# A change to a kernel

A Trainium2 kernel in raw Bass. Each change is traced through the code before it is run; then its result is given, and at the end why.

## The inputs

From the reference program:

~~~python
D_MODEL = 1024
BATCH = 1
SEQ = 256
DEPTH = 2
GRID_W = 64
CTX_LEN = 256
HEAD_DIM = 64
ROPE_BASE = 10000.0
EPS = 1e-6
NEG_INF = -1e30
ATTN_SCALE = HEAD_DIM ** -0.5
Q_BLOCK = 128
CHUNK = 128
A_GROUPS = 4
A_GROUP_DIM = 128
A_WIDTH = A_GROUPS * A_GROUP_DIM
B_HEADS = 4
B_QK_WIDTH = 2 * B_HEADS * HEAD_DIM
B_V_DIM = 2 * HEAD_DIM
B_V_WIDTH = B_HEADS * B_V_DIM
KV_START = 2 * A_WIDTH + B_QK_WIDTH
EVEN_IN = 2 * A_WIDTH + 2 * B_QK_WIDTH + B_V_WIDTH
EVEN_OUT = A_WIDTH + B_V_WIDTH
C_HEADS = 16
C_KV_HEADS = 4
C_GROUP = C_HEADS // C_KV_HEADS
WINDOW = 128
C_Q_WIDTH = C_HEADS * HEAD_DIM
C_KV_WIDTH = C_KV_HEADS * HEAD_DIM
C_IN = C_Q_WIDTH + 2 * C_KV_WIDTH
FFN_HIDDEN = ((8 * D_MODEL + 3 * 256 - 1) // (3 * 256)) * 256
N_EVEN = (DEPTH + 1) // 2
N_ODD = DEPTH // 2
CHUNK_2 = 64
SWA_HEADS = 8
SWA_KV_HEADS = 2
SWA_GROUP = SWA_HEADS // SWA_KV_HEADS
SWA_WINDOW = 128
SWA_WIN_CHUNKS = (SWA_WINDOW + CHUNK_2 - 1) // CHUNK_2
RWKV_HEADS = 4
RWKV_W_RANK = 64
def setup_inputs(seed=0):
    out = dict(first_inputs(seed))
    for name, value in second_inputs(seed + 1).items():
        if name != "x":
            out[name + "_2"] = value
    return out
def setup_inputs(seed=0):
    import zlib
    import numpy as np
    out = dict(_drawn_inputs(seed))
    spreads = {}
    factors = {'norm1_g': 4.962,
     'norm2_g': 4.889,
     'sgu_b': 2.839,
     'diff_lq1': 8.0,
     'diff_lk1': 2.965,
     'diff_lq2': 2.913,
     'diff_subln_g': 6.918,
     'odd_sink': 8.0,
     'swa_sinks_2': 8.0,
     'rwkv_w_up_2': 4.546,
     'rwkv_a0_2': 8.0,
     'rwkv_k_k_2': 6.424,
     'rwkv_k_a_2': 4.824,
     'rwkv_gn_g_2': 5.117,
     'rwkv_gn_b_2': 8.0,
     'gate_bias_2': 4.828,
     'router_b_2': 5.618}
    for name, (base, spread) in spreads.items():
        noise = np.random.default_rng([zlib.crc32(name.encode()), seed]).standard_normal(out[name].shape)
        drawn = base * np.exp(spread * noise) if base else spread * noise
        out[name] = __import__('jax').numpy.asarray(drawn.astype(out[name].dtype))
    for name, factor in factors.items():
        out[name] = (out[name] * factor).astype(out[name].dtype)
    return out
~~~

## The kernel

This version passes the check below. Parts that the changes do not touch are left out, as marked.

~~~python
from contextlib import ExitStack
import numpy as np
import concourse.bass as bass
from concourse import mybir
F32 = mybir.dt.float32
F32R = mybir.dt.float32r
U32 = mybir.dt.uint32
ALU = mybir.AluOpType
ACT = mybir.ActivationFunctionType
AX_X = mybir.AxisListType.X
P = 128
D = 1024
KD = D // P
T = 256
TC = 256
TT = T + TC
HD = 64
SCALE = HD ** -0.5
FH = 11
HID = 2 * FH * P
EXPERTS = 8
CHUNK = 4
RING = 11
SPLIT = 6
AHEAD = 4
# ... lines 26 to 30 left out
UNITS_FFN = 2 * FH + KD
# ... lines 32 to 57 left out
def constants():
# ... lines 59 to 67 left out
    half = j % 32 < 16
# ... lines 69 to 105 left out
def stream_plan():
    blocks, starts, projections = [], [], []
# ... lines 108 to 110 left out
    def tiles(name, idx, cols, k=KD, row=0, width=P):
        for c in cols:
            for kk in range(k):
                blocks.append((name, idx, row + kk * P, c, width))
    def wide(name, idx, col, n):
        for kk in range(KD):
# ... lines 117 to 119 left out
        for kk in range(k0, k0 + n):
            for c in range(CHUNK):
                blocks.append(("ada_w", (layer,), kk * P, (CHUNK * group + c) * P, P))
    def ffn(w_up, w_gate_col, w_val, w_val_idx, w_val_col, w_down, idx, didx, row, ada=None):
        pad()
        starts.append(len(blocks) // CHUNK)
        for f in range(FH):
            tiles(w_up, idx, [w_gate_col + f * P])
            tiles(w_val, w_val_idx, [w_val_col + f * P])
# ... lines 129 to 131 left out
        for j in range(KD):
            tiles(w_down, didx, [j * P], FH, row)
# ... lines 134 to 144 stand in the diff
    projections.append(len(blocks) // CHUNK)
    tiles("odd_w_qkv", (0,), [j * P for j in range(10)])
    wide("odd_w_qkv", (0,), 1280, 2)
    tiles("odd_w_out", (0,), [j * P for j in range(KD)])
    for half in range(2):
        ffn("ffn_w_in", half * FH * P, "ffn_w_in", (1,), HID + half * FH * P, "ffn_w_out", (1,), (1,), half * FH * P)
# ... lines 151 to 155 left out
        for kk in range(KD):
# ... lines 157 to 159 left out
        for kk in range(KD):
# ... lines 161 to 177 left out
def build(nc, stream, params, consts, xin, out):
    rounds = stream.shape[0] // RING
    with ExitStack() as ctx:
        def sb(name, *shape, dt=F32):
            return ctx.enter_context(nc.sbuf_tensor(name, [P, *shape], dt))
        def sem(name):
            return ctx.enter_context(nc.semaphore(name))
        ring = sb("ring", RING, CHUNK * P)
        WH, WL = sb("WH", SPLIT, CHUNK * P, dt=F32R), sb("WL", SPLIT, CHUNK * P, dt=F32R)
        X = sb("X", KD, TT)
# ... lines 188 to 190 left out
        mod = sb("mod", 2, 48, 2)
# ... lines 192 to 194 left out
        with ExitStack() as feed_forward:
            def ffb(name, *shape, dt=F32):
                return feed_forward.enter_context(nc.sbuf_tensor(name, [P, *shape], dt))
            AH, AL = ffb("AH", KD, TT, dt=F32R), ffb("AL", KD, TT, dt=F32R)
            HH, HL = ffb("HH", FH, TT, dt=F32R), ffb("HL", FH, TT, dt=F32R)
            SQF, RSF = ffb("SQF", KD, TT), ffb("RSF", TT)
            TMP = ffb("TMP", 2, TT)
# ... lines 202 to 214 stand in the diff
            return par[:, lo + a:(hi if b is None else lo + b)]
        def cn(name, a=0, b=None):
            lo, hi = CO[name]
            return con[:, lo + a:(hi if b is None else lo + b)]
# ... lines 219 to 232 left out
        SQM = view(18432 - 4096, KD, TT)
# ... lines 234 to 245 left out
        lam = small(60, 8)
        cs = small(70, 16)
        Q0, K0, U0, VG, VV = (view(2048 * n, 4, TT) for n in range(5))
        CAT0 = view(10240, KD, TT)
        VT = view(14336, 4, TT)
# ... lines 251 to 255 left out
        Q1, K1, KD1, V1 = view(0, KD, T), view(2048, 2, TT), view(3072, 4, TT), view(5120, 4, T)
# ... lines 257 to 287 left out
        w_loaded = [sem(f"w_loaded{i}") for i in range(RING)]
        w_taken = sem("w_taken")
        cond_in, first_in, x_in, tables_in = sem("cond_in"), sem("first_in"), sem("x_in"), sem("tables_in")
        a_lo = sem("a_lo")
        gemm_done, gemm_free = sem("gemm_done"), sem("gemm_free")
        w_hi, split_begun = sem("w_hi"), sem("split_begun")
        h_hi, h_lo = sem("h_hi"), sem("h_lo")
        a_hi = sem("a_hi")
        act_tmp, cw_done = sem("act_tmp"), sem("cw_done")
        silu_c = sem("silu_c")
        ada_row, ada_copied = sem("ada_row"), sem("ada_copied")
        ada_done, mod_ready = sem("ada_done"), sem("mod_ready")
        n_sq, n_mm, n_root, n_x, n_a = sem("norm_sq"), sem("norm_mm"), sem("norm_root"), sem("norm_x"), sem("norm_a")
        n_mean, n_c = sem("norm_mean"), sem("norm_centred")
        dve_chain, act_chain = sem("dve_chain"), sem("act_chain")
        at_s, at_m, at_e, at_n = sem("att_scores"), sem("att_max"), sem("att_exp"), sem("att_normed")
        at_t, at_tv, at_o, at_out = sem("att_turned"), sem("att_turned_copy"), sem("att_pv"), sem("att_out")
# ... lines 305 to 311 stand in the diff
        rw_var, rw_vroot = sem("rw_var"), sem("rw_vroot")
        top_v, top_e = sem("top_v"), sem("top_e")
        out_done = sem("out_done")
        def keys(kap, n0, n1):
            return lambda base, h: kap(h)[base:base + HD, n0:n1]
        def unit(q, k, nk, mask, sink, vals, dst, last=True, bias=None):
# ... lines 318 to 326 stand in the diff
                            b = s * HD
                            us.append(unit(Q0[b:b + HD, h, q0:q0 + P], K0[b:b + HD, h, k0:TT], TT - k0, None, None,
                                           [VV[:, t, h * P:(h + 1) * P] for t in range(2 * half, 4)],
                                           CAT0[:, 4 + h, q0:q0 + P], last=s == 1))
# ... lines 331 to 378 left out
        def _(sp):
            first_par, first_con = slice(0, FIRST_PAR), slice(0, FIRST_CON)
            sp.dma_start(par[:, first_par], params[:, first_par]).then_inc(cond_in, 16)
            for s in range(RING):
# ... lines 383 to 385 left out
                if s == 7:
                    sp.dma_start(X[:, :, :], xin).then_inc(x_in, 16)
# ... lines 388 to 390 left out
            sp.dma_start(par[:, FIRST_PAR:], params[:, FIRST_PAR:]).then_inc(tables_in, 16)
            sp.dma_start(con[:, FIRST_CON:], consts[:, FIRST_CON:]).then_inc(tables_in, 16)
# ... lines 393 to 397 left out
            sp.dma_start(out, X[:, :, 0:T]).then_inc(out_done, 16)
            sp.wait_ge(out_done, 16)
        @block.tensor
        def _(pe):
# ... lines 402 to 404 left out
            def weight(n, signal=True):
                slot, c = (n // CHUNK) % RING, n % CHUNK
                if c == 0:
                    pe.wait_ge(w_loaded[slot], 16 * (n // CHUNK // RING + 1))
# ... lines 409 to 418 left out
            def unit_begin():
                u = st["u"]
                if u >= BANKS:
                    pe.wait_ge(gemm_free, val(u - BANKS + 1, UNITS_FFN))
                st["u"] += 1
                return bank[u % BANKS]
            def tile(rhs, k, tt, m=P):
                b = unit_begin()
                for kk in range(k):
                    w = weight(st["n"])
                    mm(b[0:m, 0:tt], w[:, 0:m], rhs(kk), kk == 0, kk == k - 1, kk == k - 1)
                    st["n"] += 1
            def split_tile(o, hi, lo, k, fresh=False):
                for kk in range(k):
                    if fresh:
                        pe.wait_ge(a_lo, st["alo"] + kk + 1)
                    n, s = st["n"], st["s"]
                    c = slice(n % CHUNK * P, (n % CHUNK + 1) * P)
                    first = n % CHUNK == 0
                    if first:
                        pe.wait_ge(w_taken, val(n // CHUNK + 1, PART_CHUNKS))
                    wh, wl = (W[:, s % SPLIT, c][:, 0:o.shape[0]] for W in (WH, WL))
                    ins = pe.matmul(o, wh, hi(kk), start=kk == 0, stop=False)
                    if first:
                        ins.then_inc(split_begun, 1)
                    pe.matmul(o, wh, lo(kk), start=False, stop=False)
                    ins = pe.matmul(o, wl, hi(kk), start=False, stop=kk == k - 1)
                    st["n"] += 1
                    st["s"] += n % CHUNK == CHUNK - 1
                ins.then_inc(gemm_done, 1)
# ... lines 449 to 452 left out
            def split_tok_tiles(tiles, n):
                units = [unit_begin()[:, 0:n * P] for _ in range(tiles)]
                for kk in range(KD):
                    at, s = st["n"] % CHUNK * P, st["s"]
                    first = at == 0
                    if first:
                        pe.wait_ge(w_taken, st["n"] // CHUNK + 1)
                    wh, wl = (W[:, s % SPLIT, at:at + n * P] for W in (WH, WL))
                    for t, o in enumerate(units):
                        tok = slice(t * P, (t + 1) * P)
# ... lines 463 to 484 left out
            def split_rows(k0, n):
                for kk in range(k0, k0 + n):
                    pe.wait_ge(w_taken, st["n"] // CHUNK + 1)
# ... lines 488 to 512 left out
            def dup_unit(lhs, rhs, tt):
                b = unit_begin()
                mm(b[:, 0:tt], lhs, rhs, True, True, True)
            def norm(ni, tt, layer_norm=False):
                SQ = SQN(ni)
                if layer_norm:
                    pe.wait_ge(gemm_free, st["u"])
                    for j in range(KD):
                        ins = pe.matmul(MEAN[:, 0:tt], cn("mean_d"), X[:, j, 0:tt], start=j == 0, stop=j == KD - 1)
                    ins.then_inc(n_mean, 1)
                for j in range(KD):
                    pe.wait_ge(n_sq, KD * ni + j + 1)
                    ins = pe.matmul(NORM[:, 0:tt], cn("mean_d"), SQ[:, j, 0:tt], start=j == 0, stop=j == KD - 1)
                ins.then_inc(n_mm, 1)
            def attention(us, extra=None):
                gs, ng = groups(us)
                a0, g0 = st["a"], st["g"]
                for s in range(len(us) + 3):
# ... lines 531 to 554 left out
                    if s >= 3 and us[s - 3]["last"]:
                        u, g = us[s - 3], gs[s - 3]
                        pe.wait_ge(at_tv, g0 + g + 1)
                        if g >= 2:
                            pe.wait_ge(at_out, g0 + g - 1)
# ... lines 560 to 566 left out
                pe.wait_ge(at_out, st["g"])
# ... lines 568 to 592 left out
            def ffn(count, tt):
# ... lines 594 to 600 left out
                st["n"], st["u"], st["s"] = n0 + count * PART_CHUNKS * CHUNK, u0 + count * UNITS_FFN, s0 + count * PART_CHUNKS
                st["h"] += count * FH
            pe.wait_ge(silu_c, 1)
            pe.wait_ge(first_in, 16)
            for g in range(4):
# ... lines 606 to 621 stand in the diff
                for g in range(4):
                    mm(b[:, g * P:(g + 1) * P], VG[:, t, g * P:(g + 1) * P], pr("sgu_w", g * P, (g + 1) * P),
                       True, True, g == 3)
            ready_wait()
            def ada_step(s):
# ... lines 627 to 641 stand in the diff
                ffn_part(TT, st["u"], ada=part)
                st["h"] += FH
                if part == 0:
                    st["alo"] += KD
            norm(2, TT)
            u_q = st["u"]
# ... lines 648 to 650 left out
            for j in range(10):
                t = Q1[:, j, :] if j < 8 else K1[:, j - 8, 0:T]
                pe.wait_ge(gemm_free, u_q + j + 1)
# ... lines 654 to 667 left out
            for l in range(2):
# ... lines 669 to 688 left out
                pe.wait_ge(gemm_free, st["u"])
# ... lines 690 to 712 left out
                for m in range(8):
                    b0, cp, j = m // 4 * HD, m // 2 % 2, m % 2
                    tok = slice(cp * P, (cp + 1) * P)
# ... lines 716 to 719 left out
                for par in range(2):
                    b = unit_begin()
                    for h in range(4):
                        b0, cp, j = par * HD, h // 2, h % 2
                        tok = slice(cp * P, (cp + 1) * P)
# ... lines 725 to 819 left out
        def _(act):
            st = dict(u=0, a=0, g=0, tmp=0, s=0, h=0, ada=0, p=0, used=[0, 0], i=None)
            SQ = SQM
            def f(o, i, fn, **kw):
                return nc.scalar.activation(o, i, fn, **kw)
            def copy_rows(row):
                act.wait_ge(ada_row, st["ada"] + 1)
                f(row[0:2, :], ROWS[0:2, :], ACT.Copy).then_inc(ada_copied, 1)
                st["ada"] += 1
            def norm(ni, tt, src, dst, scale, shift, eps, split=False, rows=0, ahead=None):
                SQ, RS = SQN(ni), RSN(ni)
                for j in range(KD):
                    if ni >= 5:
                        act.wait_ge(n_c, KD * (ni - 5) + j + 1)
                    f(SQ[:, j, 0:tt], src[:, j, 0:tt], ACT.Square).then_inc(n_sq, 1)
                for _ in range(rows):
                    copy_rows(ROWM)
                if ahead is not None:
                    st["c"] = 0
                    high_parts(ahead, AHEAD)
                act.wait_ge(n_mm, ni + 1)
                f(RS[:, 0:tt], NORM[:, 0:tt], ACT.Sqrt, bias=eps).then_inc(n_root, 1)
                for j in range(KD):
                    act.wait_ge(n_x, KD * ni + j + 1)
                    for s in range(tt // T):
                        d = dst[:, j, s * T:(s + 1) * T]
                        if split:
                            ins = f(split[:, j, s * T:(s + 1) * T], SQ[:, j, s * T:(s + 1) * T], ACT.Identity,
                                    bias=shift(j, s))
                        elif shift is None:
                            ins = f(d, d, ACT.Copy, scale=scale(j, s))
                        else:
                            ins = f(d, d, ACT.Identity, scale=scale(j, s), bias=shift(j, s))
                    ins.then_inc(n_a, 1)
            def attention(us, rows=False):
                gs, ng = groups(us)
                a0, g0 = st["a"], st["g"]
                for s in range(len(us) + 2):
# ... lines 858 to 871 left out
                    if s >= 2 and us[s - 2]["last"]:
                        u, g = us[s - 2], gs[s - 2]
                        act.wait_ge(at_t, g0 + g + 1)
                        if g >= 2:
                            act.wait_ge(at_o, g0 + g - 1)
# ... lines 877 to 884 stand in the diff
                for i, j in PAIRS[st["p"]:st["p"] + n]:
                    c = st["u"]
                    act.wait_ge(gemm_done, c + 1)
                    if st["p"] >= 2:
                        act.wait_ge(gemm_free, st["used"][st["p"] % 2])
                    f(GATE[:, st["p"] % 2, :], bank[c % BANKS][:, 0:T], ACT.Sigmoid,
                      bias=pr(f"gate_b_{l}", i * KD + j, i * KD + j + 1)).then_inc(act_tmp, 1)
# ... lines 892 to 895 left out
            def high_parts(c0, upto):
                while st["c"] < upto:
                    c, s = c0 + st["c"], st["s"] + st["c"]
                    act.wait_ge(w_loaded[c % RING], val(16 * (c // RING + 1), 16 * PART_CHUNKS // RING))
                    if s >= SPLIT:
                        act.wait_ge(split_begun, val(s - SPLIT + 2, PART_CHUNKS))
                    f(WH[:, s % SPLIT, :], ring[:, c % RING, :], ACT.Copy).then_inc(w_hi, 1)
                    st["c"] += 1
            def ffn_part(c0, tt, ada, kept=False):
# ... lines 905 to 907 left out
                for q in range(FH):
# ... lines 909 to 912 left out
                    act.wait_ge(gemm_done, val(u + 1, UNITS_FFN))
                    if st["h"] + q >= 2:
                        act.wait_ge(h_lo, val(st["h"] + q - 1, FH))
                    f(TMP[:, q % 2, 0:tt], bank[u % BANKS][:, 0:tt], ACT.Silu).then_inc(act_tmp, 1)
                    high_parts(c0, gate_chunks(q, ada) + 2 + AHEAD)
                    act.wait_ge(gemm_free, val(u + 2, UNITS_FFN))
                    f(HH[:, q, 0:tt], TMP[:, q % 2, 0:tt], ACT.Copy).then_inc(h_hi, 1)
# ... lines 920 to 923 left out
            def ffn(k, count, tt, ada=False):
                c0, u0 = FFN_START[k], st["u"]
# ... lines 926 to 942 left out
            f(cs, pr("cvec"), ACT.Silu).then_inc(silu_c, 1)
            act.wait_ge(silu_c, 1)
            f(csH[:, :], cs, ACT.Copy).then_inc(a_hi, 1)
            norm_mod = lambda l, n: (lambda j, s: modg[:, 2 * l + n, j, s:s + 1])
# ... lines 947 to 959 stand in the diff
            act.wait_ge(v_var, 1)
            f(VRS, VRS, ACT.Sqrt, bias=pr("eps6")).then_inc(v_root, 1)
            act.wait_ge(lam_sum, 1)
# ... lines 963 to 981 stand in the diff
            attention(units_odd())
            st["u"] += KD
            act.wait_ge(gemm_free, st["u"])
# ... lines 985 to 996 stand in the diff
                f(FC[0:4, 3, :], FC[0:4, 2, :], ACT.Exp).then_inc(fox_e, 1)
                act.wait_ge(fox_e, l + 1)
                f(FC[0:4, 3, :], FC[0:4, 3, :], ACT.Ln, bias=1.0).then_inc(fox_ln, 1)
# ... lines 1000 to 1020 left out
                f(KNORM, KNORM, ACT.Sqrt).then_inc(rw_kroot, 1)
# ... lines 1022 to 1030 left out
                f(YS, YS, ACT.Sqrt, bias=pr("epsgn")).then_inc(rw_vroot, 1)
# ... lines 1032 to 1035 left out
                for j in range(KD):
                    act.wait_ge(n_a, KD * (5 + 2 * l) + j + 1)
                    f(AH[:, j, 0:T], X[:, j, 0:T], ACT.Copy).then_inc(a_hi, 1)
                if l == 1:
                    act.wait_ge(top_v, 1)
                    f(EE[:, 0:2], EE[:, 0:2], ACT.Exp).then_inc(top_e, 1)
# ... lines 1042 to 1048 stand in the diff
            st = dict(u=0, a=0, g=0, tmp=0, chain=0, s=0, h=0, p=0, i=None)
            SQ = SQM
            def link(ins):
                st["chain"] += 1
                ins.then_inc(dve_chain, 1)
                dve.wait_ge(dve_chain, st["chain"])
            def take():
                dve.wait_ge(gemm_done, st["u"] + 1)
                st["u"] += 1
                return bank[(st["u"] - 1) % BANKS]
            def free(ins):
                ins.then_inc(gemm_free, 1)
            def settled_but_last():
                dve.wait_ge(gemm_free, st["u"] - 1)
            def settled():
                dve.wait_ge(gemm_free, st["u"])
            marks = {}
            def mark(semaphore):
                n, slot = marks.get(semaphore.name, (0, len(marks)))
                if n:
                    dve.wait_ge(semaphore, n)
                marks[semaphore.name] = (n + 1, slot)
                V.memset(small(140 + slot, 1), 0.0).then_inc(semaphore, 1)
            def go():
                mark(ready)
            def copy_units(dsts, m=P):
                for d in dsts:
                    free(V.tensor_copy(d, take()[0:d.shape[0], 0:d.shape[1]]))
            def norm(ni, tt, src, dst, split=None, ahead=None):
                SQ, RS = SQN(ni), RSN(ni)
                if ni >= 5:
                    dve.wait_ge(n_mean, ni - 4)
                    for j in range(KD):
                        V.tensor_tensor(src[:, j, 0:tt], src[:, j, 0:tt], MEAN[:, 0:tt], ALU.subtract).then_inc(n_c, 1)
                if ahead is not None:
                    st["c"] = 0
                    low_parts(ahead, AHEAD)
                dve.wait_ge(n_root, ni + 1)
                link(V.reciprocal(RS[:, 0:tt], RS[:, 0:tt]))
                if ni >= 5:
                    dve.wait_ge(n_c, KD * (ni - 4))
                for j in range(KD):
                    if split:
                        for s in range(tt // T):
                            cols = slice(s * T, (s + 1) * T)
                            ins = V.scalar_tensor_tensor(SQ[:, j, cols], src[:, j, cols], split[0](j, s), RS[:, cols],
                                                         ALU.mult, ALU.mult)
                    else:
                        ins = V.tensor_tensor(dst[:, j, 0:tt], src[:, j, 0:tt], RS[:, 0:tt], ALU.mult)
                    ins.then_inc(n_x, 1)
                if split:
                    gain, shift, high, low = split
                    for j in range(KD):
                        dve.wait_ge(n_a, KD * ni + j + 1)
                        for s in range(tt // T):
                            cols = slice(s * T, (s + 1) * T)
                            ins = V.scalar_tensor_tensor(low[:, j, cols], SQ[:, j, cols], shift(j, s),
                                                         high[:, j, cols].bitcast(F32), ALU.add, ALU.subtract)
                        ins.then_inc(a_lo, 1)
            def projections(k, outs):
# ... lines 1109 to 1118 stand in the diff
                    dve.wait_ge(a_hi, n0 + j + 1)
                    V.tensor_tensor(low[:, j, 0:T], X[:, j, 0:T], high[:, j, 0:T].bitcast(F32),
                                    ALU.subtract).then_inc(a_lo, 1)
            def tok(dsts, chunks):
                return [(d, chunks if i == 0 else 0, None) for i, d in enumerate(dsts)]
            def rope(q, j):
                b = take()[:, 0:T]
                dve.wait_ge(gemm_free, st["u"] - 1)
# ... lines 1127 to 1136 stand in the diff
                        b = bank[s % 2][:, 0:u["nk"]]
                        dve.wait_ge(at_s, a + 1)
                        if s >= 2:
# ... lines 1140 to 1165 left out
                    if s >= 4 and us[s - 4]["last"]:
# ... lines 1167 to 1169 left out
                        V.tensor_copy(u["dst"], bank[4 + g % 2][b0:b0 + m, 0:P]).then_inc(at_out, 1)
# ... lines 1171 to 1174 left out
            def pairs(n):
                for i, j in PAIRS[st["p"]:st["p"] + n]:
# ... lines 1177 to 1185 left out
                    else:
                        free(V.tensor_tensor(PROD[:, k, :], b, GATE[:, k, :], ALU.mult))
                        dve.wait_ge(gemm_free, st["u"] - 1)
                        free(V.tensor_tensor(ACC[:, j, :], ACC[:, j, :], PROD[:, k, :], ALU.add))
                    st["p"] += 1
            def low_parts(c0, upto):
                while st["c"] < upto:
                    c, s = c0 + st["c"], st["s"] + st["c"]
                    dve.wait_ge(w_hi, val(s + 1, PART_CHUNKS))
                    V.tensor_tensor(WL[:, s % SPLIT, :], ring[:, c % RING, :], WH[:, s % SPLIT, :].bitcast(F32),
                                    ALU.subtract).then_inc(w_taken, 1)
                    st["c"] += 1
            def hidden_low(q, tt):
                dve.wait_ge(h_hi, val(st["h"] + q + 1, FH))
                V.tensor_tensor(HL[:, q, 0:tt], TMP[:, q % 2, 0:tt], HH[:, q, 0:tt].bitcast(F32), ALU.subtract).then_inc(h_lo, 1)
            def ffn_part(c0, tt, gate, ada, experts, kept=False):
# ... lines 1202 to 1204 left out
                for q in range(FH):
                    u = u0 + 2 * q + 1
                    low_parts(c0, gate_chunks(q, ada) + 2 + AHEAD)
                    dve.wait_ge(gemm_done, val(u + 1, UNITS_FFN))
# ... lines 1209 to 1218 left out
                for j in range(KD):
                    u = u0 + 2 * FH + j
                    low_parts(c0, min(part_chunks(ada), gate_chunks(FH, ada) - 2 + -(-FH * (j + 1) // CHUNK) + AHEAD))
                    dve.wait_ge(gemm_done, val(u + 1, UNITS_FFN))
                    dve.wait_ge(gemm_free, val(u - UNITS_FFN + 1, UNITS_FFN))
                    residual(j, bank[u % BANKS], tt, gate)
            def ffn(k, count, tt, gate, ada=False, experts=False):
                c0, u0 = FFN_START[k], st["u"]
# ... lines 1227 to 1235 left out
                with dve.Fori(0, count) as i:
                    st["i"] = i
                    ffn_part(c0, tt, gate, False, experts)
                st["i"] = None
                st["u"] = u0 + count * UNITS_FFN
                st["s"] += count * PART_CHUNKS
# ... lines 1242 to 1247 stand in the diff
                        ins = V.tensor_tensor(X[:, j, cols], X[:, j, cols], b[:, cols], ALU.add)
# ... lines 1249 to 1255 stand in the diff
                bias = pr(f"ada_b{l}", lo, hi).unsqueeze(2).broadcast_to([P, hi - lo, 2])
                link(V.tensor_tensor(mod[:, l, lo:hi, :], src, bias, ALU.add))
            def gains(l, n, name):
                g = pr(f"{name}{l}").unsqueeze(2).broadcast_to([P, KD, 2])
                return V.scalar_tensor_tensor(modg[:, 2 * l + n, :, :], mod[:, l, 24 * n + 8:24 * n + 16, :], 1.0, g,
                                              ALU.add, ALU.mult)
            dve.wait_ge(a_hi, 1)
            link(V.tensor_tensor(csL[:, :], cs, csH[:, :].bitcast(F32), ALU.subtract))
            dve.wait_ge(ada_done, 1)
            modulation(0, 0, 16)
# ... lines 1266 to 1287 stand in the diff
                                   lam[:, 1:2]).then_inc(lam_sum, 1)
            dve.wait_ge(v_root, 1)
            link(V.reciprocal(VRS, VRS))
            for t in range(4):
                for g in range(4):
                    n = 4 * t + g
                    ins = V.tensor_scalar(VG[:, t, g * P:(g + 1) * P], VT[:, t, g * P:(g + 1) * P], MV2[:, n, 0:1],
                                          VRS[:, n:n + 1], ALU.subtract, ALU.mult)
            ins.then_inc(v_normed, 1)
            dve.wait_ge(lam_exp, 1)
# ... lines 1298 to 1303 stand in the diff
                link(V.tensor_tensor(CAT0[:, 0:4, t * P:(t + 1) * P], b, sgub, ALU.add))
                free(V.tensor_tensor(CAT0[:, 0:4, t * P:(t + 1) * P], CAT0[:, 0:4, t * P:(t + 1) * P],
                                     U0[:, :, t * P:(t + 1) * P], ALU.mult))
            settled()
            go()
            attention(units_even(), diff=True)
# ... lines 1310 to 1324 stand in the diff
            ffn(0, 2, TT, lambda j, s: mod[:, 0, 40 + j, s:s + 1], ada=True)
            dve.wait_ge(ada_done, 3)
            modulation(1, 0, 48)
            link(gains(1, 0, "n1g"))
# ... lines 1329 to 1336 stand in the diff
            for j in range(10):
                rope(Q1[:, j, :] if j < 8 else K1[:, j - 8, 0:T], j)
            settled()
            go()
            copy_units([KD1[:, kv, :] for kv in range(4)])
# ... lines 1342 to 1345 left out
            for j in range(KD):
                residual(j, take(), T, lambda j, s: mod[:, 1, 16 + j, s:s + 1])
            settled()
            norm(3, T, X, A, (lambda j, s: modg[:, 3, j, s:s + 1], lambda j, s: mod[:, 1, 24 + j, s:s + 1], AH, AL))
# ... lines 1350 to 1361 stand in the diff
                link(V.tensor_scalar(nsink[:, 0:8], pr(f"sinks_{l}"), -1.0, None, ALU.mult))
                settled()
# ... lines 1364 to 1401 left out
                dve.wait_ge(at_out, st["g"])
# ... lines 1403 to 1422 left out
                V.tensor_tensor(EX, CC, LWV, ALU.subtract).then_inc(rw_c, 1)
# ... lines 1424 to 1548 left out
                if l == 1:
# ... lines 1550 to 1570 left out
                    copy_units([CWR[0:8, :]])
                    settled()
                    go()
# ... lines 1574 to 1580 stand in the diff
                go()
                assert st["u"] == UB[l]["ffn"], (st["u"], UB)
                if l == 1:
# ... lines 1584 to 1592 stand in the diff
        u += 23 + 6 + 4
        out[l] = {"index": u}
        u += 8 + 2 * FILLED
# ... lines 1596 to 1598 left out
        if l:
            u += 2 + 1 + EXPERTS
        out[l]["ffn"] = u
# ... lines 1602 to 1607 stand in the diff
    return gate_chunks(FH, ada) - 2 + FH * KD // CHUNK
UB = _unit_bases()
PART_CHUNKS = part_chunks(False)
FFN_START, PROJ_START = stream_plan()[1:]
def kernel(**inputs):
# ... lines 1613 to 1636 left out
    def cols(v):
# ... lines 1638 to 1677 left out
~~~

## The check

Each version is built for the chip and then run in the instruction-level simulator with its race detector on. The run must end, and the outputs must be finite and agree with the reference within bounds. A version can fail by a data race, a semaphore race, a deadlock, NaN or inf, wrong values, a read of memory that it has not written, or a refusal by the build. The simulator fills memory that was never written with NaN and refuses most reads of bytes that still belong to an earlier tile.

## Change 1, to the kernel above

~~~diff
--- before.py
+++ after.py
@@ -134,11 +134,12 @@
     for g in range(4):
         ada_rows(0, g, 0, KD)
     projections.append(len(blocks) // CHUNK)
-    tiles("even_w_in", (0,), [j * P for j in (*range(4), *range(8, 16))])
+    tiles("even_w_in", (0,), [j * P for j in (*range(8, 16), *range(4))])
     wide("even_w_in", (0,), 512, 4)
     wide("even_w_in", (0,), 2048, 4)
     for g in range(4, 12):
         ada_rows(0, g, 0, KD)
+    projections.append(len(blocks) // CHUNK)
     tiles("even_w_out", (0,), [j * P for j in range(KD)])
     for half in range(2):
         ffn("ffn_w_in", half * FH * P, "ffn_w_in", (0,), HID + half * FH * P, "ffn_w_out", (0,), (0,), half * FH * P, half)
@@ -202,13 +203,17 @@
             ROWF = ffb("ROWF", CHUNK * P)
         with ExitStack() as projecting:
             PH = projecting.enter_context(nc.sbuf_tensor("PH", [P, KD, TT], F32R))
-            projecting.enter_context(nc.sbuf_tensor("gap", [P, 10240], F32))
+            projecting.enter_context(nc.sbuf_tensor("gap0", [P, 4096], F32))
+            CL = projecting.enter_context(nc.sbuf_tensor("CL", [P, KD, TT], F32R))
+            projecting.enter_context(nc.sbuf_tensor("gap1", [P, 2048], F32))
             PL = projecting.enter_context(nc.sbuf_tensor("PL", [P, KD, TT], F32R))
         A = sb("A", KD, TT)
         S = sb("S", SCR)
         bank = [ctx.enter_context(nc.psum_tensor(f"bank{i}", [P, 512], F32)) for i in range(8)]
         NORM, ADA = bank[6], bank[7]
         ROWS = bank[6]
+        def DIFF(n):
+            return bank[7][:, 96:96 + T] if n < 6 else bank[n - 6][:, 0:T]
         MEAN = bank[7]
         def pr(name, a=0, b=None):
             lo, hi = PO[name]
@@ -305,7 +310,8 @@
         lam_sum, lam_exp = sem("lam_sum"), sem("lam_exp")
         gelu_v, v_var, v_root, v_normed = sem("gelu_v"), sem("v_var"), sem("v_root"), sem("v_normed")
         ready = sem("ready")
-        diff_sq, diff_var, diff_root = sem("diff_sq"), sem("diff_var"), sem("diff_root")
+        diff_sq, diff_mean, diff_root = sem("diff_sq"), sem("diff_mean"), sem("diff_root")
+        diff_normed = sem("diff_normed")
         fox_pre, fox_e, fox_ln = sem("fox_pre"), sem("fox_exp"), sem("fox_log")
         rw_shift, rw_low, rw_pre, rw_sig = sem("rw_shift"), sem("rw_low"), sem("rw_pre"), sem("rw_sig")
         rw_c, rw_exp, rw_ks, rw_kroot = sem("rw_c"), sem("rw_exp"), sem("rw_ks"), sem("rw_kroot")
@@ -318,9 +324,9 @@
             return dict(q=q, k=k, nk=nk, mask=mask, sink=sink, vals=vals, dst=dst, last=last, bias=bias)
         def units_even():
             us = []
-            for half in range(2):
-                k0 = half * T
-                for h in range(4):
+            for h in range(4):
+                for half in range(2):
+                    k0 = half * T
                     for qt in range(2):
                         q0 = half * T + qt * P
                         for s in range(2):
@@ -606,16 +612,14 @@
                 ada_rows(0, KD)
                 ada_turn(ROWM, done=g == 3)
             norm(0, TT)
+            pe.wait_ge(tables_in, 32)
             for j in range(12):
                 projection(TT, fresh=j == 0)
+                if 0 <= j - 2 < 8:
+                    pe.wait_ge(gemm_free, tile_unit(j - 2) + 1)
+                    dup_unit(cn("rot"), (Q0 if j - 2 < 4 else K0)[:, (j - 2) % 4, 0:T], T)
             split_tok_tiles(4, 4)
             split_tok_tiles(4, 4)
-            pe.wait_ge(tables_in, 32)
-            u_q = 4
-            for j in range(8):
-                t = (Q0 if j < 4 else K0)[:, j % 4, 0:T]
-                pe.wait_ge(gemm_free, u_q + j + 1)
-                dup_unit(cn("rot"), t, T)
             pe.wait_ge(v_normed, 1)
             for t in range(4):
                 b = unit_begin()
@@ -627,15 +631,21 @@
                 if s and s % 4 == 0:
                     ada_turn(ROWM)
                 ada_rows(2 * (s % 4), 2)
+                if s % 4 == 1 and s >= 9:
+                    diff_square_mean((s - 9) // 4)
+            def diff_square_mean(n):
+                pe.wait_ge(diff_sq, n + 1)
+                if 0 < n < 6:
+                    pe.wait_ge(diff_root, n)
+                pe.matmul(DIFF(n), cn("mean_e"), SQM[:, n // 2, n % 2 * T:(n % 2 + 1) * T],
+                          start=True, stop=True).then_inc(diff_mean, 1)
             attention(units_even(), ada_step)
             ada_turn(ROWM, done=True)
-            SQ = SQM
-            for h in range(4):
-                pe.wait_ge(diff_sq, h + 1)
-                dup_unit(cn("mean_e"), SQ[:, h, :], TT)
+            for n in (6, 7):
+                diff_square_mean(n)
             ready_wait()
             for j in range(KD):
-                tile(lambda kk: CAT0[:, kk, :], KD, TT)
+                split_tile(unit_begin()[:, :], lambda kk: PH[:, kk, :], lambda kk: CL[:, kk, :], KD)
             norm(1, TT)
             skip_to_chunk()
             for part in range(2):
@@ -877,8 +887,31 @@
                         f(ET[:, g % 2, 0:u["nk"]], bank[2 + g % 2][:, 0:u["nk"]], ACT.Copy).then_inc(at_tv, 1)
                     if rows and 1 <= s <= len(us) and s % 4 == 0:
                         copy_rows(ROWM)
+                    if rows and s < len(us):
+                        if s == 3:
+                            f(PH[:, 0:4, :], CAT0[:, 0:4, :], ACT.Copy).then_inc(a_hi, 1)
+                        if s % 4 == 0 and s >= 8:
+                            diff_square((s - 8) // 4)
+                        if s % 4 == 2 and s >= 10:
+                            diff_sqrt((s - 10) // 4)
+                        if s % 4 == 0 and s >= 12:
+                            diff_high((s - 12) // 4)
                 st["a"] += len(us)
                 st["g"] += ng
+            def diff_part(n):
+                return n // 2, slice(n % 2 * T, (n % 2 + 1) * T)
+            def diff_square(n):
+                h, cols = diff_part(n)
+                act.wait_ge(at_out, 2 * (n + 1))
+                f(SQM[:, h, cols], CAT0[:, 4 + h, cols], ACT.Square).then_inc(diff_sq, 1)
+            def diff_sqrt(n):
+                h, cols = diff_part(n)
+                act.wait_ge(diff_mean, n + 1)
+                f(SQM[:, 4 + h, cols], DIFF(n), ACT.Sqrt, bias=pr("eps6")).then_inc(diff_root, 1)
+            def diff_high(n):
+                h, cols = diff_part(n)
+                act.wait_ge(diff_normed, n + 1)
+                f(PH[:, 4 + h, cols], CAT0[:, 4 + h, cols], ACT.Copy).then_inc(a_hi, 1)
             def val(x, per):
                 return x if st["i"] is None else st["i"] * per + x
             def gates(l, n):
@@ -947,13 +980,13 @@
             norm_sh = lambda l, n: (lambda j, s: mod[:, l, 24 * n + j, s:s + 1])
             act.wait_ge(x_in, 16)
             norm(0, TT, X, A, None, norm_sh(0, 0), pr("eps6"), split=PH, rows=4, ahead=PROJ_START[0])
-            high_parts(PROJ_START[0], 16)
+            high_parts(PROJ_START[0], 30)
             for j in range(4):
-                act.wait_ge(gemm_free, j + 1)
+                act.wait_ge(gemm_free, tile_unit(8 + j) + 1)
                 f(U0[:, j, :], U0[:, j, :], ACT.Gelu)
             high_parts(PROJ_START[0], 36)
             for t in range(4):
-                act.wait_ge(gemm_free, 12 + t + 1)
+                act.wait_ge(gemm_free, 20 + t + 1)
                 f(VT[:, t, :], VT[:, t, :], ACT.Gelu).then_inc(gelu_v, 1)
             high_parts(PROJ_START[0], 40)
             st["s"] += 40
@@ -963,19 +996,23 @@
             f(lam[:, 2:4], lam[:, 0:2], ACT.Exp).then_inc(lam_exp, 1)
             st["u"] = 20
             attention(units_even(), rows=True)
-            for h in range(4):
-                act.wait_ge(at_out, 8 + 2 * (h + 1))
-                f(SQ[:, h, :], CAT0[:, 4 + h, :], ACT.Square).then_inc(diff_sq, 1)
-            act.wait_ge(diff_var, 1)
-            f(SQ[:, 4:8, :], SQ[:, 4:8, :], ACT.Sqrt, bias=pr("eps6")).then_inc(diff_root, 1)
-            act.wait_ge(gemm_free, 20 + 8 + 4 + 4 + 8)
+            st["c"] = 0
+            high_parts(PROJ_START[1], AHEAD)
+            for n in (6, 7):
+                diff_square(n)
+                diff_sqrt(n)
+                diff_high(n - 1)
+            diff_high(7)
+            high_parts(PROJ_START[1], 16)
+            st["s"] += 16
+            act.wait_ge(gemm_free, 20 + 8 + 4 + 8)
             norm(1, TT, X, A, None, norm_sh(0, 1), pr("eps6"), split=AH, ahead=FFN_START[0])
-            st["u"] = 44
+            st["u"] = 40
             ffn(0, 2, TT, ada=True)
             act.wait_ge(gemm_free, st["u"])
             act.wait_ge(mod_ready, 1)
-            norm(2, TT, X, A, None, norm_sh(1, 0), pr("eps6"), split=PH, ahead=PROJ_START[1])
-            high_parts(PROJ_START[1], 24)
+            norm(2, TT, X, A, None, norm_sh(1, 0), pr("eps6"), split=PH, ahead=PROJ_START[2])
+            high_parts(PROJ_START[2], 24)
             st["s"] += 24
             st["u"] += 10 + 4 + 10 + 4
             SINK = lambda h: pr("odd_sink", h, h + 1)
@@ -985,12 +1022,12 @@
             norm(3, T, X, A, None, norm_sh(1, 1), pr("eps6"), split=AH)
             ffn(2, 2, T)
             act.wait_ge(gemm_free, st["u"])
-            norm(4, T, X, X, lambda j, s: pr("final_g", j, j + 1), None, pr("eps6"), ahead=PROJ_START[2])
+            norm(4, T, X, X, lambda j, s: pr("final_g", j, j + 1), None, pr("eps6"), ahead=PROJ_START[3])
             for l in range(2):
                 for j in range(KD):
                     act.wait_ge(n_a, KD * (4 + 2 * l) + j + 1)
                     f(PH[:, j, 0:T], X[:, j, 0:T], ACT.Copy).then_inc(a_hi, 1)
-                high_parts(PROJ_START[2 + l], 54)
+                high_parts(PROJ_START[3 + l], 54)
                 st["s"] += 54
                 SINK = lambda h: pr(f"sinks_{l}", h, h + 1)
                 act.wait_ge(fox_pre, l + 1)
@@ -1042,7 +1079,7 @@
                 st["u"] = UB[l]["ffn"]
                 ffn(4 + 2 * l, 2 if l == 0 else EXPERTS, T)
                 norm(6 + 2 * l, T, X, X, lambda j, s: pr(f"ln2g_{l}", j, j + 1),
-                     lambda j, s: pr(f"ln2b_{l}", j, j + 1), pr("eps5"), ahead=PROJ_START[3] if l == 0 else None)
+                     lambda j, s: pr(f"ln2b_{l}", j, j + 1), pr("eps5"), ahead=PROJ_START[4] if l == 0 else None)
         @block.vector
         def _(dve):
             V = nc.vector
@@ -1109,10 +1146,10 @@
                 c0, end, total = PROJ_START[k], 0, sum(x[1] for x in outs)
                 for d, chunks, put in outs:
                     end += chunks
-                    low_parts(c0, int(min(total, -(-end // 1) + AHEAD)))
+                    low_parts(c0, min(total, end + AHEAD))
                     b = take()[0:d.shape[0], 0:d.shape[1]]
                     free(V.tensor_copy(d, b) if put is None else put(d, b))
-                st["s"] += int(total)
+                st["s"] += total
             def input_low(low, n0):
                 high = PH if low is PL else AH
                 for j in range(KD):
@@ -1127,10 +1164,28 @@
                 link(V.tensor_tensor(RT1[:, 0, :], b, cn("sin"), ALU.mult))
                 link(V.tensor_tensor(RT1[:, 1, :], q, cn("cos"), ALU.mult))
                 free(V.tensor_tensor(q, RT1[:, 0, :], RT1[:, 1, :], ALU.add))
+            def diff_norm(n):
+                h, cols = n // 2, slice(n % 2 * T, (n % 2 + 1) * T)
+                dve.wait_ge(diff_root, n + 1)
+                link(V.reciprocal(SQM[:, 4 + h, cols], SQM[:, 4 + h, cols]))
+                V.scalar_tensor_tensor(CAT0[:, 4 + h, cols], CAT0[:, 4 + h, cols], lam[:, 6:7], SQM[:, 4 + h, cols],
+                                       ALU.mult, ALU.mult).then_inc(diff_normed, 1)
+            def diff_low(n):
+                h, cols = n // 2, slice(n % 2 * T, (n % 2 + 1) * T)
+                dve.wait_ge(a_hi, 2 + n + 1)
+                V.tensor_tensor(CL[:, 4 + h, cols], CAT0[:, 4 + h, cols], PH[:, 4 + h, cols].bitcast(F32), ALU.subtract)
             def attention(us, diff=False):
                 gs, ng = groups(us)
                 a0, g0 = st["a"], st["g"]
                 for s in range(len(us) + 4):
+                    if diff and s < len(us):
+                        if s == 6:
+                            dve.wait_ge(a_hi, 2)
+                            V.tensor_tensor(CL[:, 0:4, :], CAT0[:, 0:4, :], PH[:, 0:4, :].bitcast(F32), ALU.subtract)
+                        if s % 4 == 3 and s >= 11:
+                            diff_norm((s - 11) // 4)
+                        if s % 4 == 1 and s >= 13:
+                            diff_low((s - 13) // 4)
                     if s < len(us):
                         u, a = us[s], a0 + s
                         c = slice(a % 4, a % 4 + 1)
@@ -1242,6 +1297,8 @@
                 st["h"] += count * FH
                 st["tmp"] += count * FH
             def residual(j, b, tt, gate):
+                free(residual_parts(j, b, tt, gate))
+            def residual_parts(j, b, tt, gate):
                 for s in range(tt // T):
                     cols = slice(s * T, (s + 1) * T)
                     if gate is None:
@@ -1249,7 +1306,7 @@
                     else:
                         ins = V.scalar_tensor_tensor(X[:, j, cols], b[:, cols], gate(j, s), X[:, j, cols],
                                                      ALU.mult, ALU.add)
-                free(ins)
+                return ins
             def modulation(l, lo, hi):
                 n = 2 * (hi - lo)
                 src = ADA[:, 2 * lo:2 * hi].rearrange("p (j s) -> p j s", s=2)
@@ -1266,22 +1323,27 @@
             link(gains(0, 0, "n1g"))
             norm(0, TT, X, A, (lambda j, s: modg[:, 0, j, s:s + 1], lambda j, s: mod[:, 0, j, s:s + 1], PH, PL),
                  ahead=PROJ_START[0])
-            projections(0, [(d[:, j, :], 2, None) for d in (U0, Q0, K0) for j in range(4)]
-                        + tok([VT[:, t, :] for t in range(4)], KD) + tok([VV[:, t, :] for t in range(4)], KD))
             dve.wait_ge(tables_in, 32)
-            settled()
-            for j in range(8):
-                rope((Q0 if j < 4 else K0)[:, j % 4, 0:T], j)
+            for j in range(12):
+                low_parts(PROJ_START[0], 2 * (j + 1) + AHEAD)
+                copy_units([(Q0, K0, U0)[j // 4][:, j % 4, :]])
+                if 0 <= j - 2 < 8:
+                    rope((Q0 if j - 2 < 4 else K0)[:, (j - 2) % 4, 0:T], j - 2)
+            low_parts(PROJ_START[0], 32 + AHEAD)
+            copy_units([VT[:, t, :] for t in range(4)])
             settled()
             dve.wait_ge(gelu_v, 4)
             for t in range(4):
                 for g in range(4):
                     V.bn_stats(ST6[:, 4 * t + g, :], VT[:, t, g * P:(g + 1) * P])
             link(V.memset(small(159, 1), 0.0))
+            low_parts(PROJ_START[0], 38)
             for n in range(16):
                 ins = V.bn_aggr(MV2[:, n, :], ST6[:, n, :])
             link(ins)
             V.tensor_copy(VRS, MV2[:, :, 1]).then_inc(v_var, 1)
+            low_parts(PROJ_START[0], 40)
+            st["s"] += 40
             ll = pr("lqk").rearrange("p (a b) -> p a b", a=4)
             V.tensor_tensor_reduce(SQ[:, 7, 0:64], ll[:, 0, :], ll[:, 1, :], 1.0, 0.0, ALU.mult, ALU.add, lam[:, 0:1])
             V.tensor_tensor_reduce(SQ[:, 7, 64:128], ll[:, 2, :], ll[:, 3, :], 1.0, 0.0, ALU.mult, ALU.add,
@@ -1298,6 +1360,7 @@
             link(V.tensor_tensor(lam[:, 5:6], lam[:, 3:4], lam[:, 2:3], ALU.subtract))
             link(V.tensor_scalar(lam[:, 4:5], lam[:, 5:6], -LAM_INIT, None, ALU.add))
             link(V.tensor_scalar(lam[:, 6:7], pr("subln"), 1.0 - LAM_INIT, None, ALU.mult))
+            copy_units([VV[:, t, :] for t in range(4)])
             sgub = pr("sgu_b").rearrange("p (g c) -> p g c", g=4)
             for t in range(4):
                 b = take()[:, :].rearrange("p (g c) -> p g c", g=4)
@@ -1310,15 +1373,16 @@
             dve.wait_ge(ada_done, 2)
             modulation(0, 16, 48)
             link(gains(0, 1, "n2g"))
-            copy_units([SQ[:, 4 + h, :] for h in range(4)])
-            settled()
-            mark(diff_var)
-            dve.wait_ge(diff_root, 1)
-            link(V.reciprocal(SQ[:, 4:8, :], SQ[:, 4:8, :]))
-            link(V.scalar_tensor_tensor(CAT0[:, 4:8, :], CAT0[:, 4:8, :], lam[:, 6:7], SQ[:, 4:8, :], ALU.mult, ALU.mult))
+            st["c"] = 0
+            low_parts(PROJ_START[1], AHEAD)
+            diff_low(5)
+            diff_norm(6)
+            diff_low(6)
+            diff_norm(7)
+            diff_low(7)
             go()
-            for j in range(KD):
-                residual(j, take(), TT, lambda j, s: mod[:, 0, 16 + j, s:s + 1])
+            projections(1, [(X[:, j, :], 2, lambda d, b, j=j: residual_parts(j, b, TT, lambda j, s: mod[:, 0, 16 + j, s:s + 1]))
+                            for j in range(KD)])
             settled()
             norm(1, TT, X, A, (lambda j, s: modg[:, 1, j, s:s + 1], lambda j, s: mod[:, 0, 24 + j, s:s + 1], AH, AL),
                  ahead=FFN_START[0])
@@ -1329,8 +1393,8 @@
             gains(1, 1, "n2g").then_inc(mod_ready, 1)
             settled()
             norm(2, TT, X, A, (lambda j, s: modg[:, 2, j, s:s + 1], lambda j, s: mod[:, 1, j, s:s + 1], PH, PL),
-                 ahead=PROJ_START[1])
-            projections(1, [(Q1[:, j, :], 2, None) for j in range(8)] + [(K1[:, j, :], 2, None) for j in range(2)]
+                 ahead=PROJ_START[2])
+            projections(2, [(Q1[:, j, :], 2, None) for j in range(8)] + [(K1[:, j, :], 2, None) for j in range(2)]
                         + tok([V1[:, t, :] for t in range(4)], 4))
             link(V.tensor_scalar(nsink[:, 0:16], pr("odd_sink"), -1.0, None, ALU.mult))
             settled()
@@ -1350,12 +1414,12 @@
             go()
             ffn(2, 2, T, lambda j, s: mod[:, 1, 40 + j, s:s + 1])
             settled()
-            norm(4, T, X, X, ahead=PROJ_START[2])
+            norm(4, T, X, X, ahead=PROJ_START[3])
             for l in range(2):
-                input_low(PL, 1 + 2 * KD * l)
+                input_low(PL, 10 + 2 * KD * l)
                 tiles_ = [SQ_[:, j, :] for j in range(4)] + [SK[:, 0, :]] + [RP[:, j, :] for j in range(8)]
                 tiles_ += [x[:, j, :] for x in (FQ, FK, DQ, DQI) for j in range(2)] + [DKI[:, 0, :]]
-                projections(2 + l, [(d, 2, None) for d in tiles_]
+                projections(3 + l, [(d, 2, None) for d in tiles_]
                             + [(FC[0:4, 1, :], 2, lambda d, b: V.tensor_scalar(d, b, pr(f"fbias_{l}")[0:4], None, ALU.add))]
                             + tok([SV[:, t, :] for t in range(2)], 2) + tok([DV[:, t, :] for t in range(2)], 2)
                             + tok([FV[:, t, :] for t in range(2)], 4))
@@ -1574,7 +1638,7 @@
                     copy_units([CW[:, e, :] for e in range(EXPERTS)])
                     settled()
                     go()
-                input_low(AL, 1 + 2 * KD * l + KD)
+                input_low(AL, 10 + 2 * KD * l + KD)
                 for j in range(KD):
                     ins = V.tensor_scalar(X[:, j, 0:T], X[:, j, 0:T], ALPHA, None, ALU.mult)
                 link(ins)
@@ -1584,9 +1648,9 @@
                     assert st["tmp"] == UB["tmp_experts"], (st, UB)
                 ffn(4 + 2 * l, 2 if l == 0 else EXPERTS, T, None, experts=l == 1)
                 settled()
-                norm(6 + 2 * l, T, X, X, ahead=PROJ_START[3] if l == 0 else None)
+                norm(6 + 2 * l, T, X, X, ahead=PROJ_START[4] if l == 0 else None)
 def _unit_bases():
-    u = 20 + 8 + 4 + 4 + KD + 2 * UNITS_FFN
+    u = 20 + 8 + 4 + KD + 2 * UNITS_FFN
     u += 10 + 4 + 10 + 4 + KD + 2 * UNITS_FFN
     out = {}
     for l in range(2):
@@ -1602,6 +1666,8 @@
         u += (2 if l == 0 else EXPERTS) * UNITS_FFN
     out["tmp_experts"] = 2 * FH * 3 + 2 * 4 * KD
     return out
+def tile_unit(j):
+    return j + max(0, min(j - 2, 8))
 def gate_chunks(q, ada):
     return 2 * 2 * q + 2 + (KD // 2 * sum(len(x) for x in ADA_HALVES[:q]) if ada else 0)
 def part_chunks(ada):
~~~

### Trace

1. Hunks in order.
 - Plan: `even_w_in` tiles are reordered to Q, K, U. A new projection start precedes `even_w_out`.
 - SBUF: `gap` becomes `gap0` 4096, `CL` 4096, `gap1` 2048.
 - PSUM: `DIFF(n)` is bank 7 columns 96..351 for n<6, then banks 0 and 1.
 - Semaphores: `diff_mean` and `diff_normed` come in, `diff_var` goes.
 - `units_even`: head becomes the outer loop.
 - PE: ropes interleave with projections, `diff_square_mean` is added, the output projection becomes `split_tile` on PH/CL.
 - ACT: diff square, sqrt and high parts run inside attention; `high_parts` limits and unit numbers change.
 - DVE: `diff_norm`, `diff_low`, interleaved copies, `residual_parts`.
 - Offsets: `input_low` 1→10, PROJ indices +1, `_unit_bases` −4, new `tile_unit`.

2. Memory of CL. The `projecting` stack starts where `feed_forward` started, and A then S follow at that base. PH is words 0..4095, which is A. CL begins at 4096+4096=8192, S offset 4096..8191. PL begins at 8192+4096+2048=14336, S offset 10240, the same place as before (4096+10240). S 4096..8191 is U0 and VG; VV begins at 8192. Is U0 or VG live when CL is first written, at DVE step 6? U0's last reader is the DVE gating multiply, and VG's are the SGU matmuls whose banks DVE took before `settled()`. CL does not touch Q0, K0 or VV, which attention still reads.

3. Unit numbering. PE order is P0,P1,P2,R0,P3,R1,…,P9,R7,P10,P11. `tile_unit` gives 0,1,2, then P3=4, P9=16, P10=18, P11=19, which matches. R0 waits `gemm_free`≥1 (P0 copied), R7 waits tile_unit(7)+1=13. DVE takes in the same order: copy j, then rope j−2. Totals: 20+4+4+4+8=40 on PE and DVE; ACT sets 40; `_unit_bases` has 20+8+4+KD. They agree. ACT's gelus wait for 15..20 on U0, and 21..24 on VT.

4. Can the weight pipeline lock? At trip j DVE asks for 2j+6 low parts; the last needs ACT chunk 2j+5, which waits `split_begun` ≥ 2j+1, so chunk 2j must have begun: P_j started. P_j needs w_taken 2j+1, held since trip j−1, and R_{j−3} before it needs only P_{j−3}. For j=11: 28 lows, `split_begun` 23, P11 started. ACT's 30 needs `split_begun` 25, so chunk 24, the first VT chunk, low already among the 28. Its four banks need `gemm_free` up to 18, reached at rope 7. Then 36 needs chunk 30 begun, and 40 needs chunk 34, both covered by lows up to 36. DVE's `low_parts(38)` comes after `gelu_v`, and ACT reaches its 40 after those gelus without waiting on v_var. VV is copied after `lam_exp`; PE waits `v_normed` earlier, and SGU unit 31 needs 26 frees, supplied by that copy. No cycle.

5. Tables for early rope: PE and DVE both wait `tables_in` 32 before the loop; SP issues those transfers after the first three ring fills, ahead of its later loads. RT1's address is left out. Rope now overlaps PE reads of PH and PL, so an RT1 inside either would conflict; no printed line places it there.

6. Unit order in attention. 32 units, 16 groups, group g having h=g//4 and half=(g//2)%2. Part n (h=n//2, half n%2) is groups 2n and 2n+1, so `at_out` ≥ 2(n+1) is the right count.

7. Timing of the diff chain. n=0: group 1 ends with unit 3, DVE step 7. ACT squares at step 8, PE averages at step 9, ACT roots at step 10, DVE normalises at the start of step 11, ACT makes the high part at step 12, DVE the low part at step 13. Each waits for an earlier step of another engine. Middle, n=3: 20, 21, 22, 23, 24, 25. Last in the loop: squares n=5 at 28, mean at 29, root at 30, norm n=5 at 31; high stops at n=4 (28), low at n=4 (29). Afterwards ACT does square 6, sqrt 6, high 5, square 7, sqrt 7, high 6, high 7. DVE does low 5, norm 6, low 6, norm 7, low 7. low 5 waits high 5, which follows sqrt 6, which needs PE's mean 6 only; norm 6 needs sqrt 6. high 6 needs norm 6, after low 5. No circular wait. PE reaches mean 6 after its last `ada_turn`, whose row copy ACT made at s=32.

8. `a_hi` values: csH 1, PH[0:4] 2, high n gives 3+n. `diff_low` waits 2+n+1, correct; the total is 10, so `input_low(PL, 10+…)` is right.

9. Bank 7. Does PE's `ada_turn` at s=12 collide with ACT's Sqrt of DIFF(0)? The turn needs the row copy that ACT issues at step 12, behind the step 10 Sqrt on the same queue, which the Trainium skill's PSUM page calls strict FIFO. The same holds at 16..28 and at the last turn after 32. DIFF(n+1) waits `diff_root`. DVE's `modulation(0,16,48)` reads bank 7 after `ada_done` 2, when means 6 and 7 use banks 0 and 1; that explains the split. The first matmul's `start=True` clears bits, not data (the same page), so ADA's 96 columns keep their values; DIFF starts at column 96. Whether `ada_turn` accumulates across calls is in omitted lines, though PE separates each turn from each mean.

10. Banks 0 and 1 later: the output units are 32..39. If BANKS is 6 (banks 6 and 7 being reserved), bank 0 is first written at u=36. PE first passes `ready_wait`, after DVE's `diff_low(7)`, which follows ACT's two Sqrts. Before DIFF(6), PE waited for every `at_out`.

11. SQM is S 14336..18431; its slots 0..3 are VT. VT's last read is the VG normalisation before `v_normed`, long before ACT step 8. Slots 4..7 hold roots; slot 7's lambda scratch is finished. Attention's own scratch is placed in omitted lines.

12. Output projection. 64 blocks make 16 chunks; ACT and DVE both add 16 to `s`, PE counts 16. `w_taken` for these now comes from DVE, first after `ada_done` 2, so PE's plain increments are all in. ACT's chunk 43 needs `split_begun` 39 of 40. The bank is [128,512], one bank, operands F32R as elsewhere. `residual_parts` returns its instruction, which `projections` frees.

13. After it: ACT's norm 1 waits `gemm_free` 40 before squaring X and overwriting PH through AH. AL and HH fall on dead Q0, K0, CL and part of VV. PROJ starts 2, 3 and 4 match odd and the two later layers.

14. Forecast: no fault closes against the printed lines. The riskiest new access is DIFF in bank 7 beside ADA, closed by `copy_rows(ROWM)` standing after the Sqrt on ACT and before the turn. What remains is the unseen placement of RT1 and attention scratch against PH, PL and SQM. A pass is expected.

Verdict before the run: it passes the check (chance of passing: 78 in 100).

### Result

The version passed the check.

## Why change 1 passed

A near version failed with a data race:

~~~text
PsumBankConflict: PSUM bank conflict (core 0): PE WRITE(bank7) and the earlier DVE READ(bank7) both use PSUM bank 7, partitions 0-31, and nothing orders them: the earlier instruction is DVE instruction #366 and engine PE is only synchronized with DVE instructions through #365.
Prior Instruction I-17353 : DVE TensorTensor wait:S[ada_done]>=2 out=[dt.float32@mod_set+32:[[192, 128], [1, 64]]] in=[dt.float32@bank7_set+32:[[512, 128], [1, 64]], dt.float32@par_set+35:[[2738, 128], [1, 32], [0, 2]]] op=AluOpType.add  update:S[dve_chain]++1
[cut]
~~~

From that version to this one:

~~~diff
--- before.py
+++ after.py
@@ -213,5 +213,6 @@
         NORM, ADA = bank[6], bank[7]
         ROWS = bank[6]
-        DIFF = bank[7][:, 96:96 + T]
+        def DIFF(n):
+            return bank[7][:, 96:96 + T] if n < 6 else bank[n - 6][:, 0:T]
         MEAN = bank[7]
         def pr(name, a=0, b=None):
@@ -635,7 +636,7 @@
             def diff_square_mean(n):
                 pe.wait_ge(diff_sq, n + 1)
-                if n:
+                if 0 < n < 6:
                     pe.wait_ge(diff_root, n)
-                pe.matmul(DIFF, cn("mean_e"), SQM[:, n // 2, n % 2 * T:(n % 2 + 1) * T],
+                pe.matmul(DIFF(n), cn("mean_e"), SQM[:, n // 2, n % 2 * T:(n % 2 + 1) * T],
                           start=True, stop=True).then_inc(diff_mean, 1)
             attention(units_even(), ada_step)
@@ -907,5 +908,5 @@
                 h, cols = diff_part(n)
                 act.wait_ge(diff_mean, n + 1)
-                f(SQM[:, 4 + h, cols], DIFF, ACT.Sqrt, bias=pr("eps6")).then_inc(diff_root, 1)
+                f(SQM[:, 4 + h, cols], DIFF(n), ACT.Sqrt, bias=pr("eps6")).then_inc(diff_root, 1)
             def diff_high(n):
                 h, cols = diff_part(n)
~~~

The easiest place to break is after the attention loop. PE issues the last `ada_turn(ROWM, done=True)` and then means 6 and 7, while DVE passes `dve.wait_ge(ada_done, 2)` and reads ADA, which is `bank[7]`, in `modulation(0, 16, 48)`. PE's waits at those means, on `diff_sq` and in the near version also on `diff_root`, are raised by ACT and say nothing of that DVE read.

What keeps it right is `return bank[7][:, 96:96 + T] if n < 6 else bank[n - 6][:, 0:T]`: means 6 and 7 go to banks 0 and 1. PE has by then passed `pe.wait_ge(at_out, st["g"])`, so the score readers are finished. The output units reuse those banks only after `ready_wait()`, behind `diff_low(7)`, which follows both Sqrts.

The near version kept every mean in `DIFF = bank[7][:, 96:96 + T]`. Its message names DVE #366, the `TensorTensor` that reads bank 7 from column 32, 64 wide, after `ada_done` ≥ 2; PE is synchronized only through #365. The PE instruction is cut off, so mean 6 is likely. The columns are disjoint. The deciding rule, in the message and the Trainium skill's PSUM page, is that two engines may not use one bank and quadrant unordered.

On a chip. No chip run of this version is shown, and a pass in the simulator leaves that open.

The trace in hindsight. The forecast was right. Step 9's "DIFF(n+1) waits `diff_root`" is too wide: `if 0 < n < 6` keeps that wait for means 1 to 5 only, those that reuse bank 7. Step 9 decided it: "means 6 and 7 use banks 0 and 1; that explains the split" names the exact read that the near version raced with. Step 10 closes the replacement banks: with six banks, units 36 and 37 of 32..39 are the ones on banks 0 and 1. Recounted and holding: the 40 units, `tile_unit` giving 16, 18, 19, lows 28 against `split_begun` 23, and the `a_hi` total of 10.

Step 14 ranks the ACT Sqrt against `ada_turn` as the riskiest access; the run shows that DVE's read was the closer danger. Steps 5 and 11 left RT1 and attention scratch open, step 9 `ada_turn`'s flags, and steps 4 and 10 took BANKS as 6; the pass settles the doubts for the checker only.

To carry over. When a change puts a new matmul result into spare columns of a PSUM bank that already holds another value, list every other engine's access to that bank after each write. Require that each one in the same quadrant be ordered, for instance by a wait that covers it, or take another bank, even where the columns are disjoint.
